# A change to a kernel

A Trainium2 kernel in raw Bass for eight cores. Each change is traced through the code before it is run; then its result is given, and at the end why.

## The inputs

From the reference program:

~~~python
D_MODEL = 1024
BATCH = 8
SEQ = 4096
DEPTH = 1
HEAD_DIM = 64
CONV_WIDTH = D_MODEL // 2
CONV_K = 3
LRU_WIDTH = D_MODEL
LRU_HEADS = LRU_WIDTH // HEAD_DIM
LRU_CONV_K = 4
LRU_C = 8.0
MIX_WIDTH = CONV_WIDTH + LRU_WIDTH
IN_COLS = 3 * CONV_WIDTH + 2 * LRU_WIDTH
D_FF = 4 * D_MODEL
EPS = 1e-6
def setup_inputs(seed: int = 0) -> dict:
    key = jax.random.key(seed)
    ks = jax.random.split(key, 20)
    L = DEPTH
    nrm = jax.random.normal
    x = nrm(ks[0], (BATCH, SEQ, D_MODEL), jnp.float32)
    norm_mix_g = 1.0 + 0.02 * nrm(ks[1], (L, D_MODEL), jnp.float32)
    w_in = nrm(ks[2], (L, D_MODEL, IN_COLS), jnp.float32) * D_MODEL ** -0.5
    conv_w = nrm(ks[3], (L, CONV_K, CONV_WIDTH), jnp.float32) * CONV_K ** -0.5
    rnn_conv_w = nrm(ks[4], (L, LRU_CONV_K, LRU_WIDTH), jnp.float32) * LRU_CONV_K ** -0.5
    rnn_conv_b = 0.01 * nrm(ks[5], (L, LRU_WIDTH), jnp.float32)
    w_a = nrm(ks[6], (L, LRU_HEADS, HEAD_DIM, HEAD_DIM), jnp.float32) * HEAD_DIM ** -0.5
    b_a = 0.01 * nrm(ks[7], (L, LRU_WIDTH), jnp.float32)
    w_x = nrm(ks[8], (L, LRU_HEADS, HEAD_DIM, HEAD_DIM), jnp.float32) * HEAD_DIM ** -0.5
    b_x = 0.01 * nrm(ks[9], (L, LRU_WIDTH), jnp.float32)
    a_c = jax.random.uniform(ks[10], (L, LRU_WIDTH), jnp.float32, 0.9, 0.999)
    s = a_c ** (1.0 / LRU_C)
    lru_lambda = jnp.log(s) - jnp.log1p(-s)
    g_norm_conv = 1.0 + 0.02 * nrm(ks[11], (L, CONV_WIDTH), jnp.float32)
    g_norm_rnn = 1.0 + 0.02 * nrm(ks[12], (L, LRU_WIDTH), jnp.float32)
    w_out = nrm(ks[13], (L, MIX_WIDTH, D_MODEL), jnp.float32) * MIX_WIDTH ** -0.5
    norm_mlp_g = 1.0 + 0.02 * nrm(ks[14], (L, D_MODEL), jnp.float32)
    w_mlp_in = nrm(ks[15], (L, D_MODEL, D_FF), jnp.float32) * D_MODEL ** -0.5
    w_mlp_out = nrm(ks[16], (L, D_FF, D_MODEL), jnp.float32) * D_FF ** -0.5
    final_norm_g = 1.0 + 0.02 * nrm(ks[17], (D_MODEL,), jnp.float32)
    return {"x": x, "norm_mix_g": norm_mix_g, "w_in": w_in, "conv_w": conv_w,
            "rnn_conv_w": rnn_conv_w, "rnn_conv_b": rnn_conv_b,
            "w_a": w_a, "b_a": b_a, "w_x": w_x, "b_x": b_x,
            "lru_lambda": lru_lambda, "g_norm_conv": g_norm_conv,
            "g_norm_rnn": g_norm_rnn, "w_out": w_out, "norm_mlp_g": norm_mlp_g,
            "w_mlp_in": w_mlp_in, "w_mlp_out": w_mlp_out,
            "final_norm_g": final_norm_g}
~~~

## The kernel

This version passes the check below. Parts that the changes do not touch are left out, as marked.

~~~python
import contextlib
import numpy as np
import concourse.bass as bass
import concourse.mybir as mybir
from concourse.bass_utils import run_bass_kernel_spmd
F32 = mybir.dt.float32
BF16 = mybir.dt.bfloat16
AF = mybir.ActivationFunctionType
ALU = mybir.AluOpType
AX = mybir.AxisListType
SEQ = 4096
D = 1024
T = 512
NC = SEQ // T
EPS = 1e-6
NMIX = 3
NMLP = 4
NXH, NACC, NTI, NSQ, NRT = 2, 3, 2, 2, 2
CONV12 = [(kind, i) for i in range(3) for kind in ("gc", "v", "gb")]
CONV12[8:] = [("gc", 3), ("gb", 2), ("v", 3), ("gb", 3)]
SEQ20 = [u for t in range(8) for u in (("xr", t), CONV12[t])] + CONV12[8:]
COLUMN = {"xr": 12, "gc": 4, "v": 8, "gb": 0}
ORDER28 = list(range(20, 28)) + [COLUMN[k] + i for k, i in SEQ20]
ORDER = [("gel", j) for j in range(8)] + SEQ20
POS = {u: n for n, u in enumerate(ORDER)}
POS_KINDS = ("gel", "xr", "gc", "v", "gb")
FIRST = [("xr", 0), ("gc", 0), ("xr", 1), ("v", 0)] + ORDER[0:4] + [("xr", 2), ("gb", 0)] + ORDER[4:8]
FIRST += [u for u in SEQ20 if u not in FIRST]
FIRST_CASTS = (2, 0, 3, 1, 4, 5, 6)
NTH = [{u: n for n, u in enumerate(FIRST)}] + [POS] * (NC - 1)
USED = [1 + max(NTH[0][u] for u in ORDER[4 * b:4 * b + 4]) for b in range(7)]
TURN = [(0, 1, 5, 6, 7)] + [(0, 1)] * (NC - 1)
PV_CW = 0
PV_RW = 12
PV_RB = 44
PV_BA = 52
PV_BX = 60
PV_LAM = 68
PV_GC = 76
PV_GR = 80
PV_GMIX = 88
PV_GMLP = 96
PV_GFIN = 104
NPV = 112
NBLK = 26
MLP_NEXT = {3: (4,), 7: (5,), 15: (6, 7)}
MLP_FREE = [16 * (n // 4) + (4, 8, 16, 16)[n % 4] for n in range(16)]
COST = {"W": 1.73, "xr": 1.73, "gc": 1.73, "v": 1.73, "gb": 1.73, "gel": 1.73, "gel0": 1.73, "wo": 2.6}
def pe_units(c):
    W = [("W", 0)]
    out = []
    for t in range(7):
        n = {1: 3, 4: 4}.get(t, 2)
        out += [("xr", t)] + n * W + [CONV12[t]] + (5 - n) * W
    out += [("xr", 7)] + W + [CONV12[7]] + W + [CONV12[8]] + W + CONV12[9:11] + 2 * W + CONV12[11:] + 8 * W
    for j in range(8):
        out += [("wo", j)] + W * (j < 4)
    out += 4 * W
    for j in range(8):
        out += [("gel", j)] + W
    assert out.count(W[0]) == 64
    if c == 0:
        out = [("gel0", i) if kind == "gel" else (kind, i) for kind, i in FIRST] + out[out.index(("wo", 0)):]
    units, n = [], 0
    for u in out:
        if u[0] == "W":
            if c > 0:
                units.append(("W", n))
            n += 1
        elif c < NC and (u[0] != "gel" or c + 1 < NC):
            units.append(u)
    return units
def program_order():
    ev = []
    def put(when, kind, c, i):
        ev.append((when, len(ev), kind, c, i))
    def gelu_unit(end, c, i):
        put(end - COST["gel"], "gel", c, i)
        put(end + 0.2, "gelu", c, i)
        if i % 4 == 3:
            put(end + 0.1, "ldM", c, i // 4)
    for m in range(4):
        put(-1.0, "ldX", 0, m)
    for k in range(8):
        put(0.8 * k, "sqA", 0, k)
        put(0.8 * k + 2.5, "ssA", 0, k)
        put(9.5 + 0.8 * k, "hnA", 0, k)
        put(56.0 + 0.7 * k, "gelu", 0, k)
    put(9.0, "rsA", 0, 0)
    for n in range(7):
        put(22.0 + 6.5 * n, "keepM", 0, FIRST_CASTS[n])
    for k in range(3):
        put(72.0 + 6.5 * k, "keepM", 0, 7 + k)
    base = 18.0
    for c in range(NC + 1):
        s = c - 1
        at = {}
        now = base
        for kind, i in pe_units(c):
            now += COST[kind]
            if c == 0 and kind == "xr" and i >= 3:
                now = max(now, at["xr", i - 1] + 8.0)
            elif c == 0 and kind == "wo" and i == 0:
                now = at["xr", 7] + 30.0
            at[kind, i] = now
        length = now - base
        if c == 0:
            for b in range(7):
                end = max(at["gel0" if kind == "gel" else kind, i] for kind, i in ORDER[4 * b:4 * b + 4])
                put(end + 0.05, "ldM", 0, b)
                if b >= 3:
                    put(end + 14.0, "keepW", 0, b - 3)
        for (kind, i), end in at.items():
            if kind in POS_KINDS and kind != "gel":
                put(end - COST[kind], kind, c, i)
                pos = POS[kind, i]
                if c > 0 and pos % 4 == 3:
                    put(end + 0.05, "ldM", c, pos // 4)
            if kind == "gel0":
                put(end - COST[kind], "gel", 0, i)
                put(end + 0.2, "gcp", 0, i)
            if kind == "W":
                put(end - COST["W"], "W", s, i)
                if i % 16 < 8:
                    put(end + 0.05, "relu", s, i)
                    put(end + 0.05, "z", s, i)
                else:
                    put(end + 0.05, "add", s, i)
                if i >= 56:
                    put(end + 0.05, "sqF", s, i - 56)
                    put(end + 3.6, "ssF", s, i - 56)
                if i % 16 in MLP_NEXT:
                    put(end + 0.1, "ldW", s, i)
                    for k in MLP_NEXT[i % 16]:
                        n = 4 * (i // 16) + k
                        if s == 0 and n < 16:
                            put(end + 9.0, "keepW", 0, n)
            elif kind == "gel":
                gelu_unit(end, c + 1, i)
            elif kind == "xr" and c == 0:
                put(end - 1.0, "pre", c, i)
                put(end + 0.2, "xh", c, i)
                put(end + 1.2, "his", c, i)
                put(end + 1.1, "taps", c, i)
                put(end + 3.6, "xrb", c, i)
                put(end + 5.6, "bd", c, i)
                u = end + 8.1
                if i:
                    u = max(u, u0 + 7.8)
                u0 = u
                put(u + 0.05, "exp1", c, i)
                put(u + 0.05, "ln1", c, i)
                put(u + 1.8, "exp2", c, i)
                put(u + 3.4, "ln2", c, i)
                put(u + 4.1, "st1", c, i)
                put(u + 5.6, "exp3", c, i)
                put(u + 5.4, "st2", c, i)
                put(u + 9.6, "hst", c, i)
                u = max(u, 54.0 + 1.3 * i)
                put(u + 9.7, "y", c, i)
                put(u + 10.3, "sqR", c, i)
                put(u + 12.8, "ssR", c, i)
                if i == 7:
                    put(u + 12.7, "rsR", c, 0)
                    for j in range(8):
                        put(u + 15.1 + 0.8 * j, "ysR", c, j)
                    for k in range(8):
                        put(u + 1.2 + 1.7 * k, "sqA", c + 1, k)
                        put(u + 3.4 + 1.7 * k, "ssA", c + 1, k)
                    put(u + 17.9, "rsA", c + 1, 0)
            elif kind == "xr":
                put(end - 1.0, "pre", c, i)
                put(end + 0.2, "xh", c, i)
                put(end + 1.2, "his", c, i)
                put(end + 1.1, "taps", c, i)
                put(end + 3.6, "xrb", c, i)
                put(end + 5.6, "bd", c, i)
                u = end + 8.1
                put(u + 0.05, "exp1", c, i)
# ... lines 180 to 184 left out
                put(u + 5.4, "st2", c, i)
                put(u + 9.6, "hst", c, i)
                put(u + 8.5, "y", c, i)
                put(u + 10.3, "sqR", c, i)
                put(u + 12.8, "ssR", c, i)
                if i == 7:
                    put(u + 12.7, "rsR", c, 0)
                    for j in range(8):
                        put(u + 15.1 + 0.8 * j, "ysR", c, j)
                    if c + 1 < NC:
                        for k in range(8):
                            put(end + 9.3 + 1.7 * k, "sqA", c + 1, k)
                            put(end + 11.5 + 1.7 * k, "ssA", c + 1, k)
                        put(end + 26.0, "rsA", c + 1, 0)
            elif kind == "gc":
                put(end + 0.5, "gcc", c, i)
            elif kind == "v":
                put(end - 0.05, "prA", c, i)
                put(end + 0.05, "cv", c, i)
                put(end + 1.5, "hsA", c, i)
                put(end + 3.4, "ctap", c, i)
            elif kind == "gb":
                put(end + 2.5, "cy", c, i)
                put(end + 3.4, "csq", c, i)
                if i == 3:
                    put(end + 4.8, "ssC", c, 0)
                    put(end + 5.8, "rsC", c, 0)
                    for j in range(4):
                        put(end + 7.4 + 0.8 * j, "ysC", c, j)
            elif kind == "wo":
                put(end - COST["wo"], "wo", c, i)
                put(end + 0.2, "woe", c, i)
                put(end + 1.1, "sqB", c, i)
                put(end + 2.6, "ssB", c, i)
                if c + 1 < NC:
                    put(end + 0.7, "hnA", c + 1, i)
                if i == 7:
                    put(end + 0.1, "ldO", c, 0)
                    put(end + 4.0, "rsB", c, 0)
                    for k in range(8):
                        put(end + 5.6 + 0.8 * k, "hnB", c, k)
        base += length
        if s >= 0:
            put(base + 4.0, "rsF", s, 0)
            for k in range(8):
                put(base + 5.6 + 0.9 * k, "fin", s, k)
                if k % 2:
                    put(base + 6.6 + 0.9 * k, "store", s, k // 2)
        for m in range(4):
            if c == 0:
                put(45.0 + m, "ldX", 1, m)
                put(base - 24.0 + m, "ldX", 2, m)
            elif c + 2 < NC:
                put(base + 20.0 + m, "ldX", c + 2, m)
    ev.sort()
    return [(kind, c, i) for _, _, kind, c, i in ev]
PLAN = program_order()
SQUARES = {"sqA": "ssA", "sqB": "ssB", "sqF": "ssF", "sqR": "ssR"}
SQ_NO = {(SQUARES[kind], c, i): n for n, (kind, c, i) in enumerate(p for p in PLAN if p[0] in SQUARES)}
assert list(SQ_NO) == [p for p in PLAN if p[0] in SQUARES.values()]
def build():
    nc = bass.Bass("TRN2", target_bir_lowering=False)
    x_d = nc.dram_tensor("x", [NC, 128, 8, T], F32, kind="ExternalInput").ap()
    wf_d = nc.dram_tensor("wf", [NBLK, 128, 4096], F32, kind="ExternalInput").ap()
    bd_d = nc.dram_tensor("bd", [128, 2048], F32, kind="ExternalInput").ap()
    pv_d = nc.dram_tensor("pv", [128, NPV], F32, kind="ExternalInput").ap()
    y_d = nc.dram_tensor("y", [NC, 128, 8, T], F32, kind="ExternalOutput").ap()
    ws_d = nc.dram_tensor("ws", [NBLK, 128, 4096], BF16, kind="Internal").ap()
    with contextlib.ExitStack() as es:
        def sb(name, shape, dt):
            return es.enter_context(nc.sbuf_tensor("s_" + name, shape, dt))
        def sem(name):
            return es.enter_context(nc.semaphore(name))
        mring = [sb(f"mring{i}", [128, 4096], BF16) for i in range(NMIX)]
        fring = [sb(f"fring{i}", [128, 4096], BF16) for i in range(NMLP)]
        X = [sb(f"x{b}", [128, 8, T], F32) for b in range(3)]
        zb = sb("z", [128, 8, T], BF16)
        hTa = sb("hTa", [128, 8, T], BF16)
        hTb = sb("hTb", [128, 8, T], BF16)
# ... lines 264 to 271 left out
        cvh = sb("cvh", [128, 516], F32)
        xrb = [sb(f"xrb{i}", [128, T], BF16) for i in range(2)]
        sq = [sb(f"sq{i}", [128, T], BF16) for i in range(NSQ)]
        rt = [sb(f"rt{i}", [128, T], F32) for i in range(NRT)]
        rsR = sb("rsR", [128, T], F32)
        rsA = rsF = sb("rsAF", [128, T], F32)
        rsB = rsC = sb("rsBC", [128, T], F32)
        bda = sb("bda", [128, 8, 128], BF16)
# ... lines 280 to 290 left out
        banks = [es.enter_context(nc.psum_tensor(f"bank{i}", [128, 512], F32)) for i in range(8)]
        bdst = gl[:, 0:4, :].rearrange("p a (b c) -> p (a b) c", c=128)
        d_pv, d_bd = sem("d_pv"), sem("d_bd")
        d_cast = [sem(f"d_cast{i}") for i in range(NBLK)]
        d_m1 = [sem(f"d_m1{i}") for i in range(10)]
        d_mr = [sem(f"d_mr{i}") for i in range(NMIX)]
        d_f1 = [sem(f"d_f1{i}") for i in range(NMLP)]
        d_fr = [sem(f"d_fr{i}") for i in range(NMLP)]
        d_x = [[sem(f"d_x{b}_{m}") for m in range(4)] for b in range(3)]
        d_y = [[sem(f"d_y{b}_{m}") for m in range(4)] for b in range(3)]
        g_set, v_set, a_set = sem("g_set"), sem("v_set"), sem("a_set")
        p_win, p_bd, p_ss, p_ssC, p_wo, p_W = sem("p_win"), sem("p_bd"), sem("p_ss"), sem("p_ssC"), sem("p_wo"), sem("p_W")
        a_sq, a_csq = sem("a_sq"), sem("a_csq")
        a_rsA, a_rsB, a_rsF, a_rsR, a_rsC = (sem("a_rs" + n) for n in "ABFRC")
        a_gel, a_xh, a_tap, a_xrb, a_lru = sem("a_gel"), sem("a_xh"), sem("a_tap"), sem("a_xrb"), sem("a_lru")
        a_gc, a_rl = sem("a_gc"), sem("a_rl")
        v_hnA, v_hnB, v_tap, v_st = sem("v_hnA"), sem("v_hnB"), sem("v_tap"), sem("v_st")
        v_cv, v_ct, v_cy, v_ysR, v_ysC = sem("v_cv"), sem("v_ct"), sem("v_cy"), sem("v_ysR"), sem("v_ysC")
        v_gcp, v_t0 = sem("v_gcp"), sem("v_t0")
        v_wo, v_add, v_fin = sem("v_wo"), sem("v_add"), sem("v_fin")
        g_pre, g_his, g_hst, g_y = sem("g_pre"), sem("g_his"), sem("g_hst"), sem("g_y")
        g_prA, g_hsA, g_z = sem("g_prA"), sem("g_hsA"), sem("g_z")
        def mix_in(n):
            if n < 3:
                return mring[n], d_m1[n], 16
            if n < 7:
                return fring[n - 3], d_m1[n], 16
            slot = (n - 7) % NMIX
            if n < 10:
                return mring[slot], d_m1[n], 16
            return mring[slot], d_mr[slot], 16 * ((n - 10) // NMIX + 1)
        def mlp_in(n):
            slot = n % NMLP
            if n < 16:
                return slot, d_f1[slot], 16 * (n // NMLP + 1)
            return slot, d_fr[slot], 16 * len(range(16 + (slot - 16) % NMLP, n + 1, NMLP))
        def relu_no(s, i):
            return 32 * s + 8 * (i // 16) + i % 8
        def lru_tiles(c, i):
            if c == 0:
                return X[2][:, i, :], X[2][:, i, :]
            return acc_t[(8 * c + i) % NACC][:], gl[:, i, :]
        def win_bank(c, n):
            return banks[TURN[c][n % len(TURN[c])]]
        with nc.Block() as block:
            @block.sync
            def _(e):
                def load_mix(n):
                    if n < 10 * NC:
                        blk = n % 10
                        e.wait_ge(d_cast[blk], 16)
                        tile, loaded, _ = mix_in(n)
                        e.dma_start(out=tile[:], in_=ws_d[blk]).then_inc(loaded, 16)
                def load_mlp(n):
                    if n < 16 * NC:
                        blk = 10 + n % 16
                        if n < 16 + NMLP:
                            e.wait_ge(d_cast[10 + n - NMLP], 16)
                        e.wait_ge(d_cast[blk], 16)
                        slot = n % NMLP
                        e.dma_start(out=fring[slot][:], in_=ws_d[blk]).then_inc(d_fr[slot], 16)
                def keep_mix(n):
                    tile, loaded, count = mix_in(n)
                    e.wait_ge(loaded, count)
                    e.dma_start(out=ws_d[n], in_=tile[:]).then_inc(d_cast[n], 16)
                def keep_mlp(n):
                    slot, loaded, count = mlp_in(n)
                    e.wait_ge(loaded, count)
                    e.dma_start(out=ws_d[10 + n], in_=fring[slot][:]).then_inc(d_cast[10 + n], 16)
                e.dma_start(out=pv[:], in_=pv_d).then_inc(d_pv, 16)
                for kind, c, i in PLAN:
                    if kind == "ldX":
                        if c >= 3:
                            e.wait_ge(d_y[c % 3][i], 16 * (c // 3))
                        if c == 2:
                            e.wait_ge(v_ysR, 8)
                        e.dma_start(out=X[c % 3][:, 2 * i:2 * i + 2, :], in_=x_d[c][:, 2 * i:2 * i + 2, :]).then_inc(d_x[c % 3][i], 16)
                        if c == 0 and i == 3:
                            e.dma_start(out=bdst, in_=bd_d.rearrange("p (a c) -> p a c", c=128)).then_inc(d_bd, 16)
                    elif kind == "ldM" and c > 0:
                        e.wait_ge(p_win, 28 * c + 4 * i + 4)
                        load_mix(10 * c + i + NMIX)
                    elif kind == "keepM":
                        keep_mix(i)
                    elif kind == "ldO":
                        e.wait_ge(p_wo, 8 * c + 8)
                        for k in range(3):
                            if c == 0:
                                e.wait_ge(d_cast[7 + k], 16)
                            load_mix(10 * c + 7 + k + NMIX)
                    elif kind == "ldW":
                        e.wait_ge(p_W, 64 * c + i + 1)
                        for k in MLP_NEXT[i % 16]:
                            n = 16 * c + 4 * (i // 16) + k
                            if n >= 16:
                                load_mlp(n)
                    elif kind == "keepW":
                        keep_mlp(i)
                    elif kind == "store":
                        e.wait_ge(v_fin, 8 * c + 2 * i + 2)
                        e.dma_start(out=y_d[c][:, 2 * i:2 * i + 2, :], in_=X[c % 3][:, 2 * i:2 * i + 2, :]).then_inc(d_y[c % 3][i], 16)
                for b in range(3):
                    for m in range(4):
                        e.wait_ge(d_y[b][m], 16 * len(range(b, NC, 3)))
            @block.tensor
            def _(e):
# ... lines 397 to 412 left out
                def add_square(bank, kind, c, i):
                    n = SQ_NO[kind, c, i]
                    e.wait_ge(a_sq, n + 1)
                    e.matmul(bank[:], lhsT=mean1024[:], rhs=sq[n % NSQ][:], start=(i == 0), stop=(i == 7)).then_inc(p_ss, 1)
                e.wait_ge(g_set, 1)
                for kind, c, i in PLAN:
# ... lines 419 to 439 left out
                    elif kind in POS_KINDS:
# ... lines 441 to 448 left out
                        elif c > 0:
                            e.wait_ge(v_wo, 8 * (c - 1) + 7 + n)
                        wv = tile[:].rearrange("p (k c) -> p k c", k=8)
                        k0 = pos % 4 * 128
# ... lines 453 to 455 left out
                    elif kind == "bd":
                        J = 8 * c + i
                        e.wait_ge(a_xrb, J + 1)
                        if i > 0:
                            e.wait_ge(a_lru, 9 * J - 7)
                        else:
                            e.wait_ge(a_rsA, 2 * c + 1)
                            if c == 0:
                                e.wait_ge(v_set, 6)
                            elif c == 1:
                                e.wait_ge(a_rsC, 1)
                            else:
                                e.wait_ge(a_rsF, 2 * (c - 2) + 1)
                        e.matmul(banks[2][:], lhsT=bda[:, i, :], rhs=xrb[i % 2][:], start=True, stop=True)
                        e.matmul(banks[3][:], lhsT=bdx[:, i, :], rhs=xrb[i % 2][:], start=True, stop=True).then_inc(p_bd, 1)
                    elif kind == "wo":
                        if i == 0:
                            for k in range(3):
                                _, loaded, count = mix_in(10 * c + 7 + k)
                                e.wait_ge(loaded, count)
                        if i < 2:
                            wait_taken_out(c, max(n for n in range(28) if TURN[c][n % len(TURN[c])] == i))
                        else:
                            e.wait_ge(v_wo, 8 * c + i - 1)
                        for k in range(12):
                            if i == 0 and k == 0:
                                e.wait_ge(v_ysC, 4 * c + 4)
                            elif i == 0 and k >= 4:
                                e.wait_ge(v_ysR, 8 * c + k - 3)
                            wv = mix_in(10 * c + 7 + k // 4)[0][:].rearrange("p (k c) -> p k c", k=4)
                            mm = e.matmul(banks[i % 2][:], lhsT=wv[:, k % 4, i * 128:(i + 1) * 128], rhs=ybf[:, k, :], start=(k == 0), stop=(k == 11))
                        mm.then_inc(p_wo, 1)
                    elif kind == "W":
                        q, g = i // 16, i % 16
                        u = 64 * c + i
                        if u < 3:
                            wait_taken_out(0, max(n for n in range(28) if TURN[0][n % 5] == 5 + u))
                        else:
                            s3, i3 = (u - 3) // 64, (u - 3) % 64
                            if i3 % 16 < 8:
                                e.wait_ge(a_rl, relu_no(s3, i3) + 1)
                            else:
                                e.wait_ge(v_add, relu_no(s3, i3) + 1)
                        bank = banks[5 + u % 3]
                        if g < 8:
                            slot, loaded, count = mlp_in(16 * c + 4 * q + g // 4)
                            if g % 4 == 0:
                                e.wait_ge(loaded, count)
                            if i == 0:
                                e.wait_ge(v_hnB, 8 * c + 8)
                            wv = fring[slot][:].rearrange("p (k c) -> p k c", k=8)
                            f0 = g % 4 * 128
                            for k in range(8):
                                mm = e.matmul(bank[:], lhsT=wv[:, k, f0:f0 + 128], rhs=hTb[:, k, :], start=(k == 0), stop=(k == 7))
                        else:
                            j = g - 8
                            if g == 8:
                                for k in (2, 3):
                                    slot, loaded, count = mlp_in(16 * c + 4 * q + k)
                                    e.wait_ge(loaded, count)
                            for f in range(8):
                                if g == 8:
                                    e.wait_ge(g_z, 32 * c + 8 * q + f + 1)
                                slot = (16 * c + 4 * q + 2 + f // 4) % NMLP
                                wv = fring[slot][:].rearrange("p (k c) -> p k c", k=4)
                                mm = e.matmul(bank[:], lhsT=wv[:, f % 4, j * 128:(j + 1) * 128], rhs=zb[:, f, :], start=(f == 0), stop=(f == 7))
                        mm.then_inc(p_W, 1)
            @block.scalar
            def _(e):
                def act(out, in_, func, **kw):
                    return e.activation(out=out, in_=in_, func=func, **kw)
                def square(kind, c, i, src):
                    n = SQ_NO[SQUARES[kind], c, i]
                    if n >= NSQ:
                        e.wait_ge(p_ss, n + 1 - NSQ)
                    act(sq[n % NSQ][:], src, AF.Square).then_inc(a_sq, 1)
                def rsqrt(rs, bank, done, c, scale=1.0):
                    act(rs[:], bank[:], AF.Ln, bias=EPS, scale=scale).then_inc(done, 1)
                    e.wait_ge(done, 2 * c + 1)
                    act(rs[:], rs[:], AF.Exp, scale=-0.5).then_inc(done, 1)
# ... lines 536 to 539 left out
                for kind, c, i in PLAN:
                    if kind == "sqA":
                        e.wait_ge(d_x[c % 3][i // 2], 16 * (c // 3 + 1))
                        square(kind, c, i, X[c % 3][:, i, :])
                    elif kind == "sqB":
                        e.wait_ge(v_wo, 8 * c + i + 1)
                        square(kind, c, i, X[c % 3][:, i, :])
                    elif kind == "sqF":
                        e.wait_ge(v_add, 32 * c + 24 + i + 1)
                        square(kind, c, i, X[c % 3][:, i, :])
                    elif kind == "sqR":
                        e.wait_ge(g_y, 8 * c + i + 1)
                        square(kind, c, i, lru_tiles(c, i)[1])
                    elif kind == "csq":
# ... lines 554 to 556 left out
                        act(ybf[:, i, :], yc[:, i, :], AF.Square).then_inc(a_csq, 1)
                    elif kind == "rsA":
                        e.wait_ge(p_ss, SQ_NO["ssA", c, 7] + 1)
                        if c >= 3:
                            e.wait_ge(v_fin, 8 * (c - 2))
                        elif c > 0:
                            e.wait_ge(v_hnA, 8 * c)
# ... lines 564 to 568 left out
                    elif kind == "rsF":
                        e.wait_ge(p_ss, SQ_NO["ssF", c, 7] + 1)
                        e.wait_ge(v_hnA, 8 * min(c + 3, NC))
                        if c > 0:
                            e.wait_ge(v_fin, 8 * c)
                        rsqrt(rsF, banks[2], a_rsF, c)
                    elif kind == "rsR":
                        e.wait_ge(p_ss, SQ_NO["ssR", c, 7] + 1)
                        if c > 0:
                            e.wait_ge(v_ysR, 8 * c)
# ... lines 579 to 595 left out
                    elif kind == "xh":
                        J = 8 * c + i
# ... lines 598 to 609 left out
                    elif kind == "xrb":
                        J = 8 * c + i
                        e.wait_ge(v_tap, 3 * J + 3)
                        if J >= 2:
                            e.wait_ge(p_bd, J - 1)
                        act(xrb[i % 2][:], lru_tiles(c, i)[0], AF.Copy).then_inc(a_xrb, 1)
                    elif kind == "exp1":
                        J = 8 * c + i
# ... lines 618 to 622 left out
                    elif kind == "ln1":
                        J = 8 * c + i
# ... lines 625 to 629 left out
                    elif kind == "exp2":
                        J = 8 * c + i
# ... lines 632 to 637 left out
                    elif kind == "ln2":
                        J = 8 * c + i
# ... lines 640 to 642 left out
                    elif kind == "exp3":
                        J = 8 * c + i
                        ti = ti_t[i % NTI][:]
                        e.wait_ge(v_st, 3 * J + 1)
                        act(ti, ti, AF.Exp).then_inc(a_lru, 1)
                    elif kind == "gcc":
                        I = 4 * c + i
                        n = NTH[c]["gc", i]
                        e.wait_ge(p_win, 28 * c + n + 1)
                        if c > 0:
                            e.wait_ge(v_ysC, 4 * (c - 1) + i + 1)
                        act(yc[:, i, :], win_bank(c, n)[:], AF.Copy).then_inc(a_gc, 1)
                    elif kind == "relu":
                        n = relu_no(c, i)
                        e.wait_ge(p_W, 64 * c + i + 1)
                        if n >= NRT:
                            e.wait_ge(g_z, n + 1 - NRT)
                        act(rt[n % NRT][:], banks[5 + (64 * c + i) % 3][:], AF.Relu).then_inc(a_rl, 1)
            @block.vector
            def _(e):
                def stt(out, in0, scalar, in1, op0, op1):
                    return e.scalar_tensor_tensor(out=out, in0=in0, scalar=scalar, in1=in1, op0=op0, op1=op1)
                def times(out, in_, k):
                    return e.tensor_scalar(out=out, in0=in_, scalar1=k, scalar2=None, op0=ALU.mult)
                e.wait_ge(d_pv, 16)
                times(nba[:], pv[:, PV_BA:PV_BA + 8], -1.0).then_inc(v_set, 1)
# ... lines 669 to 672 left out
                e.wait_ge(d_bd, 16)
                for k, bd in enumerate((bda, bdx)):
                    e.tensor_copy(out=bd[:], in_=bdst[:, 8 * k:8 * k + 8, :]).then_inc(v_set, 1)
                for kind, c, i in PLAN:
                    xs = X[c % 3][:, i % 8, :]
                    if kind == "hnA":
                        e.wait_ge(a_rsA, 2 * c + 2)
                        if c > 0 and i == 0:
                            e.wait_ge(p_win, 28 * c)
                        stt(hTa[:, i, :], xs, pv[:, PV_GMIX + i:PV_GMIX + i + 1], rsA[:], ALU.mult, ALU.mult).then_inc(v_hnA, 1)
                    elif kind == "gcp":
                        n = NTH[0]["gel", i]
                        e.wait_ge(p_win, n + 1)
                        e.tensor_copy(out=gl[:, i, :], in_=win_bank(0, n)[:]).then_inc(v_gcp, 1)
                    elif kind == "taps":
                        J = 8 * c + i
                        xh, acc = xh_t[i % NXH], lru_tiles(c, i)[0]
                        if c == 0:
                            e.wait_ge(a_xh, i + 1)
                            e.tensor_scalar(out=acc, in0=xh[:, 3:515], scalar1=pv[:, PV_RW + 24 + i:PV_RW + 25 + i],
                                            scalar2=pv[:, PV_RB + i:PV_RB + i + 1], op0=ALU.mult, op1=ALU.add).then_inc(v_t0, 1)
                            e.wait_ge(v_t0, i + 1)
                        else:
                            e.wait_ge(a_tap, 8 * (c - 1) + i + 1)
                        e.wait_ge(g_pre, J + 1)
                        for n, k in enumerate((2, 1, 0)):
                            if n:
                                e.wait_ge(v_tap, 3 * J + n)
                            stt(acc, xh[:, k:k + T], pv[:, PV_RW + k * 8 + i:PV_RW + k * 8 + i + 1], acc, ALU.mult, ALU.add).then_inc(v_tap, 1)
                    elif kind == "st1":
                        J = 8 * c + i
                        ti = ti_t[i % NTI][:]
                        e.wait_ge(a_lru, 9 * J + 8)
                        stt(ti, tr_t[i % NTI][:], 0.5, ti, ALU.mult, ALU.subtract).then_inc(v_st, 1)
                    elif kind == "st2":
                        J = 8 * c + i
                        ti, acc = ti_t[i % NTI][:], lru_tiles(c, i)[0]
                        e.wait_ge(a_lru, 9 * J + 9)
                        e.tensor_tensor(out=ti, in0=ti, in1=acc, op=ALU.mult).then_inc(v_st, 1)
                        e.wait_ge(v_st, 3 * J + 2)
                        if c > 0:
                            e.wait_ge(g_hst, J - 7)
                        e.tensor_tensor_scan(out=acc, data0=a_t[i % NTI][:], data1=ti, initial=hstate[:, i:i + 1],
                                             op0=ALU.mult, op1=ALU.add).then_inc(v_st, 1)
                    elif kind == "ysR":
                        e.wait_ge(a_rsR, 2 * c + 2)
                        if c > 0 and i == 0:
                            e.wait_ge(p_wo, 8 * c)
                        stt(ybf[:, 4 + i, :], lru_tiles(c, i)[1], pv[:, PV_GR + i:PV_GR + i + 1], rsR[:], ALU.mult, ALU.mult).then_inc(v_ysR, 1)
                    elif kind == "cv":
                        I = 4 * c + i
# ... lines 724 to 726 left out
                        if I > 0:
                            e.wait_ge(g_hsA, I)
                            e.wait_ge(v_ct, 3 * I)
                        e.tensor_tensor(out=cvh[:, 2:514], in0=win_bank(c, n)[:], in1=yc[:, i, :], op=ALU.mult).then_inc(v_cv, 1)
                    elif kind == "ctap":
                        I = 4 * c + i
                        y = yc[:, i, :]
                        cw = [pv[:, PV_CW + k * 4 + i:PV_CW + k * 4 + i + 1] for k in range(3)]
                        e.wait_ge(v_cv, I + 1)
                        e.wait_ge(g_prA, I + 1)
                        times(y, cvh[:, 2:514], cw[2]).then_inc(v_ct, 1)
                        e.wait_ge(v_ct, 3 * I + 1)
                        stt(y, cvh[:, 1:513], cw[1], y, ALU.mult, ALU.add).then_inc(v_ct, 1)
                        e.wait_ge(v_ct, 3 * I + 2)
                        stt(y, cvh[:, 0:512], cw[0], y, ALU.mult, ALU.add).then_inc(v_ct, 1)
                    elif kind == "cy":
                        I = 4 * c + i
                        n = NTH[c]["gb", i]
                        e.wait_ge(p_win, 28 * c + n + 1)
                        e.wait_ge(v_ct, 3 * I + 3)
                        e.tensor_tensor(out=yc[:, i, :], in0=win_bank(c, n)[:], in1=yc[:, i, :], op=ALU.mult).then_inc(v_cy, 1)
                    elif kind == "ysC":
                        e.wait_ge(a_rsC, 2 * c + 2)
                        if c > 0 and i == 0:
                            e.wait_ge(p_wo, 8 * c)
                        stt(ybf[:, i, :], yc[:, i, :], pv[:, PV_GC + i:PV_GC + i + 1], rsC[:], ALU.mult, ALU.mult).then_inc(v_ysC, 1)
                    elif kind == "woe":
                        e.wait_ge(p_wo, 8 * c + i + 1)
                        e.tensor_tensor(out=xs, in0=banks[i % 2][:], in1=xs, op=ALU.add).then_inc(v_wo, 1)
                    elif kind == "hnB":
                        e.wait_ge(a_rsB, 2 * c + 2)
                        if c > 0 and i == 0:
                            e.wait_ge(p_W, 64 * (c - 1) + 56)
                        stt(hTb[:, i, :], xs, pv[:, PV_GMLP + i:PV_GMLP + i + 1], rsB[:], ALU.mult, ALU.mult).then_inc(v_hnB, 1)
                    elif kind == "add":
                        n = relu_no(c, i)
                        e.wait_ge(p_W, 64 * c + i + 1)
                        if i >= 16:
                            e.wait_ge(v_add, n - 7)
                        e.tensor_tensor(out=xs, in0=banks[5 + (64 * c + i) % 3][:], in1=xs, op=ALU.add).then_inc(v_add, 1)
                    elif kind == "fin":
                        e.wait_ge(a_rsF, 2 * c + 2)
                        stt(xs, xs, pv[:, PV_GFIN + i:PV_GFIN + i + 1], rsF[:], ALU.mult, ALU.mult).then_inc(v_fin, 1)
            @block.gpsimd
            def _(e):
                def first_mix(n):
                    tile, loaded, _ = mix_in(n)
                    if n >= 7:
                        e.wait_ge(p_win, USED[n - 7])
                        e.wait_ge(d_cast[n - 7], 16)
                    e.dma_start(out=tile[:], in_=wf_d[n]).then_inc(loaded, 16)
                def first_mlp(n):
                    if n < NMLP:
                        e.wait_ge(p_win, USED[n + 3])
                        e.wait_ge(d_cast[n + 3], 16)
                    else:
                        e.wait_ge(p_W, MLP_FREE[n - NMLP])
                        e.wait_ge(d_cast[10 + n - NMLP], 16)
                    slot = n % NMLP
                    e.dma_start(out=fring[slot][:], in_=wf_d[10 + n]).then_inc(d_f1[slot], 16)
                e.memset(mean1024[:], 1.0 / 1024).then_inc(g_set, 1)
                e.wait_ge(d_x[0][3], 16)
                for n in FIRST_CASTS:
                    first_mix(n)
                e.memset(histA[:], 0.0).then_inc(g_set, 1)
# ... lines 792 to 794 left out
                for kind, c, i in PLAN:
                    J, I = 8 * c + i, 4 * c + i
# ... lines 797 to 802 left out
                    elif kind == "his":
                        e.wait_ge(a_xh, J + 1)
                        e.wait_ge(g_pre, J + 1)
                        e.tensor_copy(out=histB[:, i, :], in_=xh_t[i % NXH][:, 512:515]).then_inc(g_his, 1)
                    elif kind == "ldM" and c == 0:
                        if i < 3:
                            first_mix(7 + i)
                        else:
                            first_mlp(i - 3)
                    elif kind == "ldW" and c == 0:
                        for k in MLP_NEXT[i % 16]:
                            if 4 * (i // 16) + k < 16:
                                first_mlp(4 * (i // 16) + k)
                    elif kind == "hst":
                        e.wait_ge(v_st, 3 * J + 3)
                        e.tensor_copy(out=hstate[:, i:i + 1], in_=lru_tiles(c, i)[0][:, T - 1:T]).then_inc(g_hst, 1)
                    elif kind == "y":
# ... lines 820 to 822 left out
                        if c == 0:
                            e.wait_ge(g_hst, i + 1)
                        e.tensor_tensor(out=product, in0=acc, in1=gl[:, i, :], op=ALU.mult).then_inc(g_y, 1)
                    elif kind == "prA":
                        if I > 0:
                            e.wait_ge(v_ct, 3 * I)
                        if c > 0:
                            e.wait_ge(g_hsA, I - 3)
                        e.tensor_copy(out=cvh[:, 0:2], in_=histA[:, i, :]).then_inc(g_prA, 1)
                    elif kind == "hsA":
                        e.wait_ge(v_cv, I + 1)
                        e.wait_ge(g_prA, I + 1)
                        e.tensor_copy(out=histA[:, i, :], in_=cvh[:, 512:514]).then_inc(g_hsA, 1)
                    elif kind == "z":
                        n = relu_no(c, i)
                        e.wait_ge(a_rl, n + 1)
                        e.tensor_tensor(out=zb[:, i % 8, :], in0=rt[n % NRT][:], in1=rt[n % NRT][:], op=ALU.mult).then_inc(g_z, 1)
    return nc
def _pack_params(conv_w, rnn_conv_w, rnn_conv_b, b_a, b_x, lru_lambda, g_norm_conv, g_norm_rnn,
                 g_mix, g_mlp, g_fin):
    def cols(v):
        return np.ascontiguousarray(v.reshape(-1, 128).T)
    parts = []
    parts.append(np.concatenate([cols(conv_w[0, k]) for k in range(3)], axis=1))
    parts.append(np.concatenate([cols(rnn_conv_w[0, k]) for k in range(4)], axis=1))
    for v in (rnn_conv_b[0], b_a[0], b_x[0], lru_lambda[0], g_norm_conv[0], g_norm_rnn[0],
              g_mix[0], g_mlp[0], g_fin):
        parts.append(cols(v))
    pv = np.ascontiguousarray(np.concatenate(parts, axis=1).astype(np.float32))
    assert pv.shape == (128, NPV), pv.shape
    return pv
# ... lines 854 to 869 left out
def _block_diagonal(w_a, w_x):
    out = np.zeros((128, 2, 8, 128), np.float32)
    for i, w in enumerate((w_a, w_x)):
        for h in range(2):
            out[64 * h:64 * h + 64, i, :, 64 * h:64 * h + 64] = w[h::2].transpose(1, 0, 2)
    return out.reshape(128, 2048)
def _by_channel(x):
    return np.ascontiguousarray(x.reshape(NC, T, 8, 128).transpose(0, 3, 2, 1))
def _by_token(y):
    return np.ascontiguousarray(y.transpose(0, 3, 2, 1)).reshape(SEQ, D)
# ... lines 880 to 895 left out
~~~

## The check

Each version is built for the chip and then run in the instruction-level simulator with its race detector on. The run must end, and the outputs must be finite and agree with the reference within bounds. A version can fail by a data race, a semaphore race, a deadlock, NaN or inf, wrong values, a read of memory that it has not written, or a refusal by the build. The simulator fills memory that was never written with NaN and refuses most reads of bytes that still belong to an earlier tile.

## Change 1, to the kernel above

~~~diff
--- before.py
+++ after.py
@@ -24,9 +24,8 @@
 ORDER = [("gel", j) for j in range(8)] + SEQ20
 POS = {u: n for n, u in enumerate(ORDER)}
 POS_KINDS = ("gel", "xr", "gc", "v", "gb")
-FIRST = [("xr", 0), ("gc", 0), ("xr", 1), ("v", 0)] + ORDER[0:4] + [("xr", 2), ("gb", 0)] + ORDER[4:8]
-FIRST += [u for u in SEQ20 if u not in FIRST]
-FIRST_CASTS = (2, 0, 3, 1, 4, 5, 6)
+FIRST = ORDER[8:16] + ORDER[0:4] + ORDER[16:20] + ORDER[4:8] + ORDER[20:28]
+FIRST_CASTS = (2, 3, 0, 4, 1, 5, 6)
 NTH = [{u: n for n, u in enumerate(FIRST)}] + [POS] * (NC - 1)
 USED = [1 + max(NTH[0][u] for u in ORDER[4 * b:4 * b + 4]) for b in range(7)]
 TURN = [(0, 1, 5, 6, 7)] + [(0, 1)] * (NC - 1)
@@ -85,23 +84,21 @@
         put(0.8 * k, "sqA", 0, k)
         put(0.8 * k + 2.5, "ssA", 0, k)
         put(9.5 + 0.8 * k, "hnA", 0, k)
-        put(56.0 + 0.7 * k, "gelu", 0, k)
+        put(72.0 + 0.7 * k, "gelu", 0, k)
     put(9.0, "rsA", 0, 0)
     for n in range(7):
-        put(22.0 + 6.5 * n, "keepM", 0, FIRST_CASTS[n])
+        put((24.0, 37.0, 50.0, 75.0, 78.0, 81.0, 84.0)[n], "keepM", 0, (2, 0, 1, 3, 4, 5, 6)[n])
     for k in range(3):
-        put(72.0 + 6.5 * k, "keepM", 0, 7 + k)
-    base = 18.0
+        put(90.0 + 6.5 * k, "keepM", 0, 7 + k)
+    base = 22.0
     for c in range(NC + 1):
         s = c - 1
         at = {}
         now = base
         for kind, i in pe_units(c):
             now += COST[kind]
-            if c == 0 and kind == "xr" and i >= 3:
-                now = max(now, at["xr", i - 1] + 8.0)
-            elif c == 0 and kind == "wo" and i == 0:
-                now = at["xr", 7] + 30.0
+            if c == 0 and kind == "wo" and i == 0:
+                now = base + 88.0
             at[kind, i] = now
         length = now - base
         if c == 0:
@@ -142,12 +139,9 @@
                 put(end + 0.2, "xh", c, i)
                 put(end + 1.2, "his", c, i)
                 put(end + 1.1, "taps", c, i)
-                put(end + 3.6, "xrb", c, i)
-                put(end + 5.6, "bd", c, i)
-                u = end + 8.1
-                if i:
-                    u = max(u, u0 + 7.8)
-                u0 = u
+                u = 32.0 + 7.4 * i + 7.6 * (i >= 6)
+                put(u - 3.5, "xrb", c, i)
+                put(u - 1.5, "bd", c, i)
                 put(u + 0.05, "exp1", c, i)
                 put(u + 0.05, "ln1", c, i)
                 put(u + 1.8, "exp2", c, i)
@@ -155,19 +149,19 @@
                 put(u + 4.1, "st1", c, i)
                 put(u + 5.6, "exp3", c, i)
                 put(u + 5.4, "st2", c, i)
-                put(u + 9.6, "hst", c, i)
-                u = max(u, 54.0 + 1.3 * i)
-                put(u + 9.7, "y", c, i)
+                put(u + 9.0, "hst", c, i)
+                u = max(u, 70.0 + 1.4 * i)
+                put(u + 9.1, "y", c, i)
                 put(u + 10.3, "sqR", c, i)
-                put(u + 12.8, "ssR", c, i)
+                put(u + 12.3, "ssR", c, i)
                 if i == 7:
                     put(u + 12.7, "rsR", c, 0)
                     for j in range(8):
                         put(u + 15.1 + 0.8 * j, "ysR", c, j)
                     for k in range(8):
-                        put(u + 1.2 + 1.7 * k, "sqA", c + 1, k)
-                        put(u + 3.4 + 1.7 * k, "ssA", c + 1, k)
-                    put(u + 17.9, "rsA", c + 1, 0)
+                        put(u + 13.5 + 0.9 * k, "sqA", c + 1, k)
+                        put(u + 15.5 + 0.9 * k, "ssA", c + 1, k)
+                    put(u + 23.5, "rsA", c + 1, 0)
             elif kind == "xr":
                 put(end - 1.0, "pre", c, i)
                 put(end + 0.2, "xh", c, i)
@@ -232,7 +226,7 @@
                     put(base + 6.6 + 0.9 * k, "store", s, k // 2)
         for m in range(4):
             if c == 0:
-                put(45.0 + m, "ldX", 1, m)
+                put(70.0 + 0.2 * m, "ldX", 1, m)
                 put(base - 24.0 + m, "ldX", 2, m)
             elif c + 2 < NC:
                 put(base + 20.0 + m, "ldX", c + 2, m)
@@ -307,9 +301,9 @@
         v_hnA, v_hnB, v_tap, v_st = sem("v_hnA"), sem("v_hnB"), sem("v_tap"), sem("v_st")
         v_cv, v_ct, v_cy, v_ysR, v_ysC = sem("v_cv"), sem("v_ct"), sem("v_cy"), sem("v_ysR"), sem("v_ysC")
         v_gcp, v_t0 = sem("v_gcp"), sem("v_t0")
-        v_wo, v_add, v_fin = sem("v_wo"), sem("v_add"), sem("v_fin")
+        v_wo, v_z, v_add, v_fin = sem("v_wo"), sem("v_z"), sem("v_add"), sem("v_fin")
         g_pre, g_his, g_hst, g_y = sem("g_pre"), sem("g_his"), sem("g_hst"), sem("g_y")
-        g_prA, g_hsA, g_z = sem("g_prA"), sem("g_hsA"), sem("g_z")
+        g_prA, g_hsA = sem("g_prA"), sem("g_hsA")
         def mix_in(n):
             if n < 3:
                 return mring[n], d_m1[n], 16
@@ -324,7 +318,7 @@
             if n < 16:
                 return slot, d_f1[slot], 16 * (n // NMLP + 1)
             return slot, d_fr[slot], 16 * len(range(16 + (slot - 16) % NMLP, n + 1, NMLP))
-        def relu_no(s, i):
+        def ffn_no(s, i):
             return 32 * s + 8 * (i // 16) + i % 8
         def lru_tiles(c, i):
             if c == 0:
@@ -493,9 +487,9 @@
                         else:
                             s3, i3 = (u - 3) // 64, (u - 3) % 64
                             if i3 % 16 < 8:
-                                e.wait_ge(a_rl, relu_no(s3, i3) + 1)
+                                e.wait_ge(a_rl, ffn_no(s3, i3) + 1)
                             else:
-                                e.wait_ge(v_add, relu_no(s3, i3) + 1)
+                                e.wait_ge(v_add, ffn_no(s3, i3) + 1)
                         bank = banks[5 + u % 3]
                         if g < 8:
                             slot, loaded, count = mlp_in(16 * c + 4 * q + g // 4)
@@ -515,7 +509,7 @@
                                     e.wait_ge(loaded, count)
                             for f in range(8):
                                 if g == 8:
-                                    e.wait_ge(g_z, 32 * c + 8 * q + f + 1)
+                                    e.wait_ge(v_z, 32 * c + 8 * q + f + 1)
                                 slot = (16 * c + 4 * q + 2 + f // 4) % NMLP
                                 wv = fring[slot][:].rearrange("p (k c) -> p k c", k=4)
                                 mm = e.matmul(bank[:], lhsT=wv[:, f % 4, j * 128:(j + 1) * 128], rhs=zb[:, f, :], start=(f == 0), stop=(f == 7))
@@ -653,10 +647,10 @@
                             e.wait_ge(v_ysC, 4 * (c - 1) + i + 1)
                         act(yc[:, i, :], win_bank(c, n)[:], AF.Copy).then_inc(a_gc, 1)
                     elif kind == "relu":
-                        n = relu_no(c, i)
+                        n = ffn_no(c, i)
                         e.wait_ge(p_W, 64 * c + i + 1)
                         if n >= NRT:
-                            e.wait_ge(g_z, n + 1 - NRT)
+                            e.wait_ge(v_z, n + 1 - NRT)
                         act(rt[n % NRT][:], banks[5 + (64 * c + i) % 3][:], AF.Relu).then_inc(a_rl, 1)
             @block.vector
             def _(e):
@@ -758,8 +752,12 @@
                         if c > 0 and i == 0:
                             e.wait_ge(p_W, 64 * (c - 1) + 56)
                         stt(hTb[:, i, :], xs, pv[:, PV_GMLP + i:PV_GMLP + i + 1], rsB[:], ALU.mult, ALU.mult).then_inc(v_hnB, 1)
+                    elif kind == "z":
+                        n = ffn_no(c, i)
+                        e.wait_ge(a_rl, n + 1)
+                        e.tensor_tensor(out=zb[:, i % 8, :], in0=rt[n % NRT][:], in1=rt[n % NRT][:], op=ALU.mult).then_inc(v_z, 1)
                     elif kind == "add":
-                        n = relu_no(c, i)
+                        n = ffn_no(c, i)
                         e.wait_ge(p_W, 64 * c + i + 1)
                         if i >= 16:
                             e.wait_ge(v_add, n - 7)
@@ -833,10 +831,6 @@
                         e.wait_ge(v_cv, I + 1)
                         e.wait_ge(g_prA, I + 1)
                         e.tensor_copy(out=histA[:, i, :], in_=cvh[:, 512:514]).then_inc(g_hsA, 1)
-                    elif kind == "z":
-                        n = relu_no(c, i)
-                        e.wait_ge(a_rl, n + 1)
-                        e.tensor_tensor(out=zb[:, i % 8, :], in0=rt[n % NRT][:], in1=rt[n % NRT][:], op=ALU.mult).then_inc(g_z, 1)
     return nc
 def _pack_params(conv_w, rnn_conv_w, rnn_conv_b, b_a, b_x, lru_lambda, g_norm_conv, g_norm_rnn,
                  g_mix, g_mlp, g_fin):
~~~

### Trace

1. The diff, hunk by hunk.
   - `FIRST`/`FIRST_CASTS`: the chunk-0 projection order and the order of the seven casting loads. `NTH[0]` and `USED` follow, and so do banks 0, 1, 5, 6, 7.
   - Prologue `put`s: gelu at 72, new `keepM` times and block order, `keepM` 7..9 at 90, `base` 22, no pacing of `xr`, `wo` 0 at base+88.
   - Chunk-0 LRU times: `u = 32.0 + 7.4 * i + 7.6 * (i >= 6)`, with `xrb`, `bd`, `hst`, `y`, `ssR` and the chunk-1 `sqA`/`ssA`/`rsA` moved.
   - `ldX` 1 at 70.
   - `g_z` becomes `v_z`, and `relu_no` becomes `ffn_no`.
   - `W` and `relu` wait on `v_z`. The `z` multiply moves from GpSimd to Vector (`rt`, `zb`).

2. `FIRST` has 8+4+4+4+8 = 28 units. Blocks of `ORDER` are: 2 = xr0,gc0,xr1,v0; 3 = xr2,gb0,xr3,gc1; 4 = xr4,v1,xr5,gb1; 5 = xr6,gc2,xr7,v2; 6 = gc3,gb2,v3,gb3. The order is thus blocks 2,3,0,4,1,5,6, matching `FIRST_CASTS`. `USED` is 12, 20, 4, 8, 16, 24, 28 for blocks 0..6. No unit is missing or doubled.

3. Does the seven-load preamble on GpSimd stall? `first_mix(n)` for n < 7 has no wait, only the earlier `e.wait_ge(d_x[0][3], 16)`. That semaphore comes from Sync's `ldX` of chunk 0 at plan time -1. Targets are `mring[0..2]` and `fring[0..3]`, all distinct. Closed: every `d_m1[0..6]` reaches 16.

4. Plan times for chunk 0. `now` starts at 22 and each unit adds 1.73, since the `max(now, at["xr", i - 1] + 8.0)` line is gone.
   - Position 3 ends at 28.92, position 7 at 35.84, position 11 at 42.76.
   - Position 15 ends at 49.68, 19 at 56.60, 23 at 63.52, 27 at 70.44.
   - These are the `end` values of blocks 2, 3, 0, 4, 1, 5, 6.
   - `ldM` comes 0.05 after each `end`. For b >= 3, `put(end + 14.0, "keepW", 0, b - 3)` gives `keepW` 0 at 49.84, `keepW` 1 at 63.68, `keepW` 2 at 77.52 and `keepW` 3 at 84.44.

5. The `keepM` times pair `(24.0, 37.0, 50.0, 75.0, 78.0, 81.0, 84.0)` with `(2, 0, 1, 3, 4, 5, 6)`. Blocks 2, 0, 1 are stored at 24, 37, 50 and blocks 3, 4, 5, 6 at 75, 78, 81, 84. On Sync, sorted by time, the order is: `keepM` 2 (24), `keepM` 0 (37), `keepW` 0 (49.84), `keepM` 1 (50), `keepW` 1 (63.68), `ldX` 1 (70), `keepM` 3 (75). So `keepW` 0 now precedes `keepM` 3. Is that harmful?

6. What `keepW` 0 waits for: `slot, loaded, count = mlp_in(n)` with n = 0 returns slot 0, `d_f1[0]`, 16 * (0 // 4 + 1) = 16. Then `e.wait_ge(loaded, count)` stands on Sync ahead of everything later in that engine's stream. The only printed increment of `d_f1[0]` for this count is `first_mlp(0)`: `e.dma_start(out=fring[slot][:], in_=wf_d[10 + n]).then_inc(d_f1[slot], 16)`. Loads n = 4, 8, 12 use the same slot but are issued later on the same queue.

7. What `first_mlp(0)` waits for: it is called on GpSimd at `ldM` c = 0, i = 3 (time 35.89). For n < `NMLP` it runs `e.wait_ge(p_win, USED[n + 3])`, that is 8, then `e.wait_ge(d_cast[n + 3], 16)`, that is `d_cast[3]`. `fring[0]` held block 3, whose bf16 copy must reach `ws_d` first.

8. Who raises `d_cast[3]`? `keep_mix(3)` has `.then_inc(d_cast[n], 16)`, and runs only at `keepM` 3 on Sync, position 75. `keep_mlp` raises `d_cast[10 + n]`, never index 3. The loop is therefore:
   - Sync at `keepW` 0 waits for `d_f1[0]` >= 16.
   - GpSimd at `ldM` 3 waits for `d_cast[3]` >= 16 before it issues that load.
   - Sync issues the store that raises `d_cast[3]` only after `keepW` 0.

   Each engine has its own instruction stream with its own program counter, as the Trainium skill (the big picture page) states, so a wait cannot be passed by a later instruction of that stream.

9. Can another path break the loop? The skipped lines of GpSimd's preamble are three lines amid memsets; no printed line there issues an MLP load. In the version before, `keepM` 3 stood third, at 22 + 13 = 35, and block 3 contained xr3, paced after position 14 of the old order, so its `keepW` came at about 59 or later. The diff turned that order around by bringing xr3 and gc1 forward and moving `keepM` 3 to 75. Blocks 4 and 1 repeat the pattern (`keepW` 1 at 63.68 against `keepM` 4 at 78).

10. Does anything else fail before that? The import-time assertion on `SQ_NO`: chunk-0 `sqR` precedes `ssR` by 2.0 throughout, `sqA` of chunk 1 runs at 104.9 to 111.2 and `ssA` at 106.9 to 113.2. `sqB` 0 at 111.1 falls between `sqA` 6 (110.3) and `sqA` 7 (111.2), and `ssB` 0 at 112.6 between 112.3 and 113.2. Both lists agree, so the build reaches its instructions.

11. The early LRU moves: `xrb` waits `v_tap` 3J+3 and, from J = 2, `p_bd` J-1; `bd` waits `a_xrb` and `a_lru` 9J-7. Each move keeps its semaphore. The wait of `wait_taken_out` on the five banks is left out of the listing.

12. The `z` move: `a_rl` n+1 is waited before `rt[n % NRT]` is read, and `relu` waits `v_z` n-1 before reuse. A tile of `zb` is rewritten in the next quarter after eight `relu` steps gated by `W` matmuls in PE order. Vector's `tensor_tensor` with both inputs from one `rt` tile, bf16 out in SBUF, is a plain form, with equal start partitions. `v_z` takes over every `g_z` wait. This code first runs in chunk 1's interval, well after the stall.

13. Weighing: the cycle between Sync's `keepW` 0 and GpSimd's `first_mlp(0)` depends on no timing of the chip, since both engines meet those waits in program order. Tensor may finish the resident blocks, but `mring`/`fring` never receive the MLP weights. The forecast is that the run stops with Sync and GpSimd waiting on each other in chunk 0; a race in the hidden early lines would be the only rival.

Verdict before the run: it deadlocks (chance of passing: 2 in 100).

### Result

The version deadlocked.

~~~text
DeadlockException: Deadlock detected!
simulate(): machine quiescent with 5 timeline(s) still parked — deadlock:
  Core 0: PL waits for SP, SP waits for PL.
  Core 0: PL is stuck at I-16859 (EventSemaphore, just before kernel.py:784): d_cast3 (Sem105) is 0 and must be >= 16. SP I-67 (DMACopy, kernel.py:349) would add 16, but comes 11 instructions after I-56, where SP is stuck.
  Core 0: SP is stuck at I-56 (EventSemaphore, just before kernel.py:353): d_f10 (Sem141) is 0 and must be >= 16. PL I-16860 (DMACopy, kernel.py:784) would add 16, but comes 1 instruction after I-16859, where PL is stuck; 3 more instructions would add to it.
  Core 0: ACT is stuck at I-9776 (EventSemaphore, just before kernel.py:520): v_st (Sem199) is 6 and must be >= 7. DVE I-13588 (TensorScalarPtr, kernel.py:658) would add 1, but comes 28 instructions after I-13560, where DVE is stuck; 185 more instructions would add to it.
  Core 0: PE is stuck at I-969 (EventSemaphore, just before kernel.py:448): v_cv (Sem200) is 1 and must be >= 2. DVE I-13570 (TensorTensor, kernel.py:724) would add 1, but comes 10 instructions after I-13560, where DVE is stuck; 30 more instructions would add to it.
  Core 0: DVE is stuck at I-13560 (EventSemaphore, just before kernel.py:658): g_pre (Sem211) is 4 and must be >= 5. PL I-16867 (TensorCopy, kernel.py:800) would add 1, but comes 8 instructions after I-16859, where PL is stuck; 59 more instructions would add to it.
~~~

## Trying a fix

Steps 5 to 8 found it: SP I-56 is `keepW` 0 on d_f10, PL I-16859 is `first_mlp(0)` on d_cast3. Stores must follow `FIRST_CASTS`, each before its `ldM`. The same slip: `woe` 0 (110.2) precedes `ysR` 5 to 7 (110.5 to 112.1), which `wo` 0 needs.

~~~diff
--- before.py
+++ after.py
@@ -88,5 +88,5 @@
     put(9.0, "rsA", 0, 0)
     for n in range(7):
-        put((24.0, 37.0, 50.0, 75.0, 78.0, 81.0, 84.0)[n], "keepM", 0, (2, 0, 1, 3, 4, 5, 6)[n])
+        put(24.0 + 6.5 * n, "keepM", 0, FIRST_CASTS[n])
     for k in range(3):
         put(90.0 + 6.5 * k, "keepM", 0, 7 + k)
@@ -99,5 +99,5 @@
             now += COST[kind]
             if c == 0 and kind == "wo" and i == 0:
-                now = base + 88.0
+                now = base + 94.0
             at[kind, i] = now
         length = now - base
~~~

Stores of blocks 2, 3, 0, 4, 1, 5, 6 fall at 24 to 63, each ahead of its `ldM` (28.97 to 70.49) and `keepW`. `wo` 0 ends at 116, so `woe` 0 follows `ysR` 7, and `hnA` of chunk 1 follows `rsA` at 114.9. The remaining risk is `ssC` at 75.24, now ahead of `bd` 6: a left-out wait or bank choice there could fail. A pass is more likely than not. Chance of passing: 72 in 100.

The patched version deadlocked.

~~~text
DeadlockException: Deadlock detected!
simulate(): machine quiescent with 5 timeline(s) still parked — deadlock:
  Core 0: PE waits for ACT, ACT waits for PE.
  Core 0: PE is stuck at I-1076 (EventSemaphore, just before kernel.py:433): a_lru (Sem193) is 54 and must be >= 64. ACT I-9887 (Activation, kernel.py:520) would add 1, but comes 20 instructions after I-9867, where ACT is stuck; 521 more instructions would add to it.
  Core 0: ACT is stuck at I-9867 (EventSemaphore, just before kernel.py:520): p_ssC (Sem179) is 0 and must be >= 4. PE I-1078 (Matmult, kernel.py:433) would add 1, but comes 2 instructions after I-1076, where PE is stuck; 31 more instructions would add to it.
[cut]
~~~

### A second try, on top of the first

The first try's faults are gone, since SP and PL no longer block each other; a third, which they hid, shows. PE I-1076 needs a_lru 64 and holds 54; ACT I-9867 needs p_ssC 4 and holds 0. Each LRU tile adds 9 to a_lru, so 54 ends tile 5 and 64 is the first activation of `exp1` 7. In chunk 0 gb3 ends at 70.44, which puts `ssC` at 75.24 and `rsC` at 76.24. The change's formula `32.0 + 7.4 * i + 7.6 * (i >= 6)` puts `exp1` 7 at 91.45. Thus `ssC` on PE blocks `bd` 6 and `bd` 7 behind it, while `rsC` on ACT blocks the `exp1` it needs. The message is cut after these two engines. Chunk 0 has to plan `ssC`, `rsC` and `ysC` after 91.45; the new LRU times can then stay.

~~~diff
--- before.py
+++ after.py
@@ -202,4 +202,6 @@
                 put(end + 3.4, "csq", c, i)
                 if i == 3:
+                    if c == 0:
+                        end += 18.0
                     put(end + 4.8, "ssC", c, 0)
                     put(end + 5.8, "rsC", c, 0)
~~~

`ssC` moves to 93.24, after `exp1` 7; `rsC` moves to 94.24 and the four `ysC` to 95.84 through 98.24. `wo` 0 needs them only at 113.4, and `rsB` overwrites the shared tile later still. `ssA` of chunk 1 starts at 106.9, when `rsC` has read its bank. Later chunks keep their distances. Left-out waits could still hide another inversion, but each printed one in chunk 0 now has its producer planned first, or slightly late without a cycle. Chance of passing: 86 in 100.

The patched version passed the check.

The pass confirms the three edits together. The `wo` edit was tested by no run alone, and no chip ran the patched version. It cures both cycles shown, but gives up the late stores of blocks 3 to 6 and plans chunk 0's `ssC` 18 later. "Stores must follow `FIRST_CASTS`" is too strong: `keepM` before `keepW` breaks that cycle. "The first try's faults are gone" was shown for `keepW` only. The bank shared with `rsC` is a guess at left-out lines. "Chunk 0 has to plan `ssC`, `rsC` and `ysC` after 91.45" is too strict for `ssC`: to break the cycle shown, it need only follow `bd` 7 (89.90) on PE, while `rsC` must follow `exp1` 7 on ACT.

## Why change 1 failed

The rule comes from the code and the Trainium skill's architecture page: each engine runs its own instruction stream, so no later instruction passes a wait. A chip would hang too; not run there.

The first fault is on Sync: `keepW` 0 stood ahead of `keepM` 3, on whose store the load that `keepW` 0 awaits depends. The same waits stood in the passing kernel, where `keepM` 3 was at 35 and `keepW` 0 at 59.68.

The second run shows the same kind of cycle between Tensor and Scalar: a matmul that waits for the last tile's activation may not be planned ahead of the `bd` which that activation needs. Before the change the pacing of `xr` put `exp1` 7 at 84.10 and `ssC` at 89.40. The change moved the LRU times and left `ssC` tied to gb3, which then ended earlier.

By the printed lines `wo` 0 has the same form, though no run reached it unmended. Before the change, `ysR` 7 stood at 104.75 and `woe` 0 at 106.15.

The trace in hindsight. The forecast was right. Steps 5 to 8 decided it, and the message confirms both waits and both increments.

Step 9, "Blocks 4 and 1 repeat the pattern", is false for block 1. It has no `keepW`, since `b >= 3` is required, and its `keepM` is at 50. The repeats are block 4 (63.68 against 78) and block 5 (77.52 against 81); block 6 escapes (84.44 after 84).

Step 9, "paced after position 14", is false: xr3 is position 14 and the pacing does not bind (43.95 against 41.57).



Step 13 left open whether Tensor finishes the resident blocks; the result shows PE parked on `v_cv`. It named a race in hidden lines as the only rival, yet a second deadlock lay behind the first.

Step 10 stopped at the order of the squares and did not set `woe` 0 against `ysR` 5 to 7. Step 11, "Each move keeps its semaphore", is true but not enough: it followed the moved LRU steps and passed over `ssC`, which was left behind ahead of `bd` 6. The wait that decided there is in left-out lines; the second message shows it.

To carry over. When a change reorders or retimes a plan that feeds several in-order engines, list for each wait, also of the steps that the change left in place, the instruction that raises its semaphore, and check that this instruction does not stand later in a stream already held by a wait depending on it.
